# A change to a kernel

A Trainium2 kernel in Tile. Each change is traced through the code before it is run; then its result is given, and at the end why.

## The inputs

From the reference program:

~~~python
D_MODEL = 2048
BATCH = 1
SEQ = 256
DEPTH = 1
DEC_BATCH = 8
DEC_SEQ = 8
PAST_LEN = 2048
PAGE_SIZE = 128
MIX_WIDTH = D_MODEL
RET_HEADS = 4
RET_DK = MIX_WIDTH // (4 * RET_HEADS)
RET_DV = 2 * RET_DK
RET_CHUNK = 128
NSA_HEADS = 8
NSA_KV_HEADS = 2
NSA_HD = MIX_WIDTH // (2 * NSA_HEADS)
NSA_GROUP = NSA_HEADS // NSA_KV_HEADS
CMP_BLOCK = 32
CMP_STRIDE = 16
CMP_HIDDEN = 2 * NSA_HD
SLC_BLOCK = 64
N_SELECT = 16
WINDOW = 512
NSA_QBLOCK = 32
N_BRANCH = 3
D_FF = ((8 * D_MODEL // 3 + 255) // 256) * 256
ROPE_THETA = 10000.0
LN_EPS = 1e-5
ALPHA = (2.0 * DEPTH) ** 0.25
BETA = (8.0 * DEPTH) ** -0.25
RET_Q = RET_HEADS * RET_DK
RET_V = RET_HEADS * RET_DV
NSA_Q = NSA_HEADS * NSA_HD
NSA_KV = NSA_KV_HEADS * NSA_HD
kernel_name = 'hymba_retnet_nsa_macaron_decoder'
F32 = jnp.float32
_first_inputs = setup_inputs
_narrow_inputs = setup_inputs
~~~

The reference program's inputs, by name, type and shape:

~~~text
x_prompt: float32 [1, 256, 2048]
x_sample: float32 [8, 8, 2048]
state_ret: float32 [1, 8, 4, 128, 256]
cache_nsa_kv: float32 [1, 160, 128, 4, 2, 128]
cache_win: float32 [1, 8, 512, 2, 2, 128]
page_table: int32 [8, 16]
ffn1_w_up: float32 [1, 2048, 11264]
ffn1_w_down: float32 [1, 5632, 2048]
ln1_g: float32 [1, 2048]
ln1_b: float32 [1, 2048]
w_in: float32 [1, 2048, 5656]
w_out: float32 [1, 2048, 2048]
ret_gn_g: float32 [1, 1024]
ret_gn_b: float32 [1, 1024]
cmp_pos_k: float32 [1, 32, 128]
cmp_w1_k: float32 [1, 32, 128, 256]
cmp_w2_k: float32 [1, 256, 128]
cmp_pos_v: float32 [1, 32, 128]
cmp_w1_v: float32 [1, 32, 128, 256]
cmp_w2_v: float32 [1, 256, 128]
ln2_g: float32 [1, 2048]
ln2_b: float32 [1, 2048]
ffn2_w_up: float32 [1, 2048, 11264]
ffn2_w_down: float32 [1, 5632, 2048]
ln3_g: float32 [1, 2048]
ln3_b: float32 [1, 2048]
~~~

## The kernel

This version passes the check below. Parts that the changes do not touch are left out, as marked.

~~~python
import math
import numpy as np
import concourse.bass as bass
import concourse.tile as tile
from concourse import mybir
F32 = mybir.dt.float32
F32R = mybir.dt.float32r
I32 = mybir.dt.int32
AF = mybir.ActivationFunctionType
ALU = mybir.AluOpType
AX = mybir.AxisListType
D = 2048
KT = 16
NT = 320
DFF = 5632
FT = 44
ALPHA = 2.0 ** 0.25
EPS = 1e-5
NEG = -1.0e30
SCALE = 128.0 ** -0.5
PAST = 2048
NTMP = 5
def pack_cols(w, groups):
    k = w.shape[0]
    out = []
    for g in groups:
        cols = np.concatenate([w[:, a:b] for a, b in g], axis=1)
        out.append(cols.reshape(k // 256, 2, 128, cols.shape[1]).transpose(0, 2, 1, 3))
    a = np.stack(out)
    return np.ascontiguousarray(a.reshape(-1, 128, 2 * a.shape[-1]))
# ... lines 31 to 34 left out
def host_inputs(x_prompt, x_sample, state_ret, cache_nsa_kv, cache_win, page_table,
# ... lines 36 to 41 left out
    m["xT"] = c(x.T.reshape(KT, 128, NT).transpose(1, 0, 2))
    m["vecs"] = c(np.concatenate([vec_tiles(v[0]) for v in (
        ln1_g, ln1_b, ln2_g, ln2_b, ln3_g, ln3_b, ret_gn_g, ret_gn_b)], axis=1))
    m["wup1"] = pack_cols(ffn1_w_up[0], up_groups())
# ... lines 46 to 54 stand in the diff
    for n, w1, w2 in (("k", cmp_w1_k, cmp_w2_k), ("v", cmp_w1_v, cmp_w2_v)):
        m["cw1" + n] = c(w1[0].reshape(2, 8, 2, 128, 256).transpose(1, 3, 2, 0, 4).reshape(8, 128, 1024))
        m["cw2" + n] = c(w2[0].reshape(2, 128, 128).transpose(1, 0, 2))
    m["cpos"] = c(np.stack([cmp_pos_k[0].T, cmp_pos_v[0].T], axis=1))
    pool = cache_nsa_kv[0]
    for i, n in ((0, "pkc"), (1, "pvc")):
# ... lines 61 to 68 stand in the diff
    m.update(constants())
    return m
def constants():
# ... lines 72 to 75 left out
    cos, sin = np.cos(ang).astype(f), np.sin(ang).astype(f)
    ct, st = np.concatenate([cos, cos]), np.concatenate([-sin, sin])
    p = np.arange(128)
    tri = np.where(p[None, :] <= p[:, None], 0.0, NEG)
    cm = np.full((128, 2, 2, 16, 2), NEG)
    for qt in range(2):
        for kv in range(2):
            for n in range(15):
                cm[:, qt, kv, n, kv] = np.where(16 * n + 31 <= 128 * qt + p, 0.0, NEG)
    cs = np.zeros((128, 128))
# ... lines 86 to 88 left out
    wm = np.where(np.arange(8)[None, :] > i[:, None], 0.0, NEG)
    t16 = np.arange(16)
    mn = np.where((t16[None, :] // 8 == bl[:, None]) & (t16[None, :] % 8 <= i[:, None]), 0.0, NEG)
    n = np.arange(127)[:, None]
    k = np.arange(32)[None, :]
    cover = np.zeros((128, 32))
    cover[:127] = np.clip(np.minimum(n * 16 + 32, (k + 1) * 64) - np.maximum(n * 16, k * 64), 0, None) / 32
    head = (p // 32 % 2) * 4 + p // 8 % 4
    hm = np.zeros((128, 8, 3))
    hm[p, head] = 1.0
    selt = np.zeros((128, 4, 128))
    for g in range(4):
# ... lines 101 to 107 stand in the diff
    dms = np.zeros((128, 4, 64))
# ... lines 109 to 123 left out
    c2 = [dmt, dms, dec, sdp, sds, own, selx]
# ... lines 125 to 138 stand in the diff
        self.n += 1
        return self.sb.tile(shape, dt, name=f"{tag}_{self.n}", tag=tag, bufs=bufs)
    def p(self, tag, bufs=1):
        self.n += 1
        return self.ps.tile([128, 512], F32, name=f"{tag}_{self.n}", tag=tag, bufs=bufs)
# ... lines 144 to 146 left out
    def mm3(self, out, wh, wl, xh, xl, start, stop, us=0.136):
# ... lines 148 to 151 left out
        self.clock += 3 * us
    def split(self, hi, lo, src):
# ... lines 154 to 184 stand in the diff
        self.raws, self.halves = {}, {}
    def w_load(self):
        r = self.t([128, 1024], "raw", bufs=4)
        self.nc.sync.dma_start(out=r, in_=self.wq[self.n_dma])
        self.raws[self.n_dma] = r
# ... lines 190 to 212 left out
    def sweep(self, nkt, rhs, evac, pre=None, order=(0, 1, 2, 3)):
        acc = [None] * 4
        nch = nkt // 2
        for c in range(nch):
            wh, wl = self.w_next()
            if pre:
                pre(c)
            for j in range(4):
                if c == 0:
                    acc[j] = self.p(f"m{j}")
                for k in range(2):
                    kt = 2 * c + k
                    xh, xl = rhs(kt)
                    o = k * 512 + order[j] * 128
                    self.mm3(acc[j][:, :NT], wh[:, o:o + 128], wl[:, o:o + 128], xh, xl, kt == 0, kt == nkt - 1)
                if c == nch - 1:
                    evac(j, acc[j][:, :NT])
                yield
    def start(self):
        self.xh, self.xl = [None] * KT, [None] * KT
        raw = [self.t([128, 6, NT], f"G{5 + i}") for i in range(3)]
# ... lines 234 to 242 left out
        for kt in (2 * q, 2 * q + 1):
# ... lines 244 to 258 left out
    def ffn_up(self, pre=None, hook=None):
# ... lines 260 to 265 left out
            def evac(j, ps):
                if j % 2 == 0:
                    st["a"] = self.t([128, NT], "t", bufs=NTMP)
                    nc.scalar.activation(st["a"], ps, AF.Silu)
                else:
                    i, r = self.g_slot(2 * s + j // 2)
                    if self.g[i] is None:
                        self.g[i] = self.t([128, 6 if i < 6 else 4, NT], f"G{i}")
                    nc.vector.tensor_tensor(self.g[i][:, r], st["a"], ps, op=ALU.mult)
            yield from self.sweep(KT, self.x_rhs, evac, pre if s == 0 else None, (0, 2, 1, 3))
    def ffn_down(self, coef, hook=None):
# ... lines 277 to 290 left out
        for sw in range(4):
            def rhs(kt):
                i, r = self.g_slot(kt)
                return rg[sw, i][0][:, r], rg[sw, i][1][:, r]
            def pre(c):
                part(22 * sw + c + 2)
# ... lines 297 to 308 stand in the diff
            t1 = self.t([128, NT], "t", bufs=NTMP)
            nc.scalar.activation(t1, self.xl[m].bitcast(F32), AF.Copy, scale=coef)
            d = self.t([128, NT], f"xl{m}")
            nc.vector.scalar_tensor_tensor(d, self.xh[m].bitcast(F32), coef, t1, op0=ALU.mult, op1=ALU.add)
            self.d[m] = d
            yield 0.8
    def ln_accumulate(self, m):
        nc = self.nc
        sq = self.t([128, NT], "t", bufs=NTMP)
# ... lines 318 to 324 stand in the diff
            nc.gpsimd.tensor_tensor(self.acc_d, self.acc_d, self.d[m], op=ALU.add)
# ... lines 326 to 331 stand in the diff
        elif j == 3:
            self.spawn(self.ln_shift(), 2.0)
    def ln_shift(self):
# ... lines 335 to 340 left out
        pc = self.p("x0")
        self.mm(pc[:, :NT], self.ones, s, True, True, 0.54)
        nc.scalar.activation(self.shift, pc[:, :NT], AF.Copy, scale=0.5)
# ... lines 344 to 349 stand in the diff
    def ln_stats(self, eps, ta, tb):
# ... lines 351 to 375 left out
        for step in range(KT + 2):
# ... lines 377 to 388 left out
    def constants(self):
# ... lines 390 to 396 left out
        nc.sync.dma_start(out=self.vecs, in_=self.I["vecs"])
        self.ident = self.t([128, 128], "ident")
# ... lines 399 to 404 stand in the diff
        for n in "kv":
            w = self.t([128, 2, 128], f"cw2{n}")
# ... lines 407 to 422 stand in the diff
    def pages(self, outs, name, b, j):
        a = b * 16 + j
        _, at = self.nc.values_load_multi_w_load_instructions(
            self.pts[0:1, a:a + len(outs)], engines=(mybir.EngineType.SP,), min_val=0, max_val=159,
# ... lines 427 to 432 stand in the diff
        return r
    def cw_split(self, i, r):
        tl = self.t([128, 2, 1024], f"G{i}", F32R)
        self.split(tl[:, 0], tl[:, 1], r)
        self.cw[i] = tl
    def cx_load(self, kb, parts=(0, 1, 2, 3)):
        kind, b = divmod(kb, 8)
# ... lines 440 to 462 left out
        raw = {}
# ... lines 464 to 511 left out
        nc.scalar.activation(u, u, AF.Tanh, scale=math.sqrt(2.0 / math.pi))
# ... lines 513 to 515 left out
        pc = self.posc[:, 2 * kind:2 * kind + 2]
# ... lines 517 to 525 left out
        po = self.p("x0" if 8 * kind + b == 15 else f"m{2 + b % 2}")
# ... lines 527 to 538 left out
    def rope(self, ps, dst, scale=None):
        nc = self.nc
        sw = self.t([128, NT], "t", bufs=NTMP)
        sc = 1.0 if scale is None else scale
# ... lines 543 to 545 left out
        nc.vector.scalar_tensor_tensor(t1, ps, sc, self.k_ct, op0=ALU.mult, op1=ALU.mult)
        nc.gpsimd.tensor_tensor(sw, sw, self.k_st, op=ALU.mult)
        nc.gpsimd.tensor_tensor(dst, t1, sw, op=ALU.add)
    def nsa_storage(self):
# ... lines 550 to 552 left out
        self.vn = self.t([128, 2048], "G4")
# ... lines 554 to 558 left out
        self.grow = m[:, 1520:1532].rearrange("p (g r) -> p g r", g=4)
        self.oc = m[:, 1532:2044].rearrange("p (g d) -> p g d", g=4)
        v = self.vn
# ... lines 562 to 567 stand in the diff
    def kcp(self, v):
# ... lines 569 to 575 left out
    def w_in_nsa(self):
        nc = self.nc
        def evac_q(kv):
            def f(j, ps):
                self.rope(ps, self.q_of(4 * kv + j))
                if j == 3:
                    src = self.Q[kv][:, 0:1280].rearrange("p (h t) -> p h t", h=4)[:, :, 256:320]
                    for b in range(8):
                        nc.gpsimd.tensor_copy(self.qs[:, 2 * b + kv].rearrange("p (h i) -> p h i", h=4),
                                              src[:, :, 8 * b:8 * b + 8])
            return f
# ... lines 587 to 592 left out
        def evac_slc(j, ps):
            dst = self.ks(j) if j < 2 else self.kvt[:, 2 + j]
            if j < 2:
                self.rope(ps, dst)
# ... lines 597 to 602 stand in the diff
                self.rope(ps, dst)
# ... lines 604 to 625 stand in the diff
        for c in range(2):
            wh, wl = self.w_next()
            for k in range(8):
                kt = 8 * c + k
# ... lines 630 to 647 left out
        po = self.p("x3")
# ... lines 649 to 651 left out
        hm = self.k_hm
        for g in range(4):
            nc.vector.tensor_tensor(tm[:, 24 * g:24 * g + 24], po[:, 32 * g:32 * g + 24], hm, op=ALU.mult)
        self.gates_done = True
        nc.vector.tensor_reduce(self.grow, tm[:, 0:96].rearrange("p (g h r) -> p g r h", g=4, h=8),
                                axis=AX.X, op=ALU.add)
    def v_natural(self):
        nc = self.nc
        src = [self.kvt[:, 4], self.kvt[:, 5], self.vwt[:, 0], self.vwt[:, 1]]
        for tt in range(3):
            n = 128 if tt < 2 else 64
            pt = self.p("x3")
            for c in range(4):
                nc.tensor.transpose(pt[:n, 128 * c:128 * c + 128], src[c][:, 128 * tt:128 * tt + n], self.ident)
            self.clock += 0.44
            if tt < 2:
                nc.scalar.activation(self.vnat[:, tt].rearrange("p c d -> p (c d)"), pt, AF.Copy)
            else:
                nc.scalar.activation(self.vnew[0:64].rearrange("p c d -> p (c d)"), pt[0:64, 0:256], AF.Copy)
                nc.vector.tensor_copy(self.vnew[64:128].rearrange("p c d -> p (c d)"), pt[0:64, 256:512])
            yield 1.5
# ... lines 673 to 678 stand in the diff
        for kind in range(2):
            for v in range(2):
                src = self.kvt[:, 2 * kind + v, 0:256].rearrange("p (n s) -> p s n", s=16)
# ... lines 682 to 709 stand in the diff
            yield 1.0
            pf = self.p("x3")
# ... lines 712 to 714 left out
            for f in range(2):
                pc = self.posc[:, 2 * kind + f:2 * kind + f + 1]
# ... lines 717 to 720 left out
            po = self.p("x3")
# ... lines 722 to 732 left out
        self.pc_done = True
    def small(self):
        return self.t([128, 8], "sc", bufs=16)
    def coltile(self, ps, c, lhs, rhs, start, stop, us):
        for j in range(4):
            self.mm(ps[32 * j:32 * j + 32, c], lhs(j), rhs(j // 2, j % 2), start, stop, us)
    def softmax(self, s, sc, gate, parts=None):
        nc = self.nc
        nc.vector.tensor_reduce(sc[:, 1:2], s, axis=AX.X, op=ALU.max, negate=True)
        nc.scalar.activation(s, s, AF.Exp, bias=sc[:, 1:2], accum_out=sc[:, 2:3])
        nc.vector.reciprocal(sc[:, 0:1], sc[:, 2:3])
# ... lines 744 to 800 stand in the diff
            an = a[:, 0:30].rearrange("p (n o) -> p n o", o=1).broadcast_to([128, 30, 30])
# ... lines 802 to 811 left out
            nc.vector.tensor_tensor(r0, r0, r1, op=ALU.add)
            yield 0.8
            nc.vector.tensor_reduce(a[:, 32:62], r0, axis=AX.X, op=ALU.add)
# ... lines 815 to 847 stand in the diff
            nc.scalar.activation(sw[:, 8:512], px[:, 8:512], AF.Copy, scale=SCALE)
            nc.vector.scalar_tensor_tensor(sw[:, 512:528], pn[:, 16:32], SCALE, mn, op0=ALU.mult, op1=ALU.add)
# ... lines 850 to 858 stand in the diff
                    px.rearrange("p (k r) -> p k r", r=64), SCALE,
                    self.bm[:, g, 8 * c:8 * c + 8].rearrange("p (k o) -> p k o", o=1).broadcast_to([128, 8, 64]),
                    op0=ALU.mult, op1=ALU.add)
                if c == 0:
                    self.softmax(sw[:, :528], scw, self.grow[:, g, 2:3])
                    nc.vector.tensor_scalar(sw[:, :528], sw[:, :528], scw[:, 0:1], None, op0=ALU.mult)
                yield 1.0
# ... lines 866 to 884 stand in the diff
                if c % 2:
# ... lines 886 to 889 left out
                for k in range(n):
                    rhs = (lambda b, v: self.vnew[:, v]) if c == 5 else (lambda b, v: vt[:, b, k, 128 * v:128 * v + 128])
                    self.coltile(po, slice(0, 128), lambda j: pt[:, 128 * k + 32 * j:128 * k + 32 * j + 32],
# ... lines 893 to 905 stand in the diff
            yield 0.5
        self.b_done = True
    def w_in_ret(self):
        nc = self.nc
# ... lines 910 to 916 stand in the diff
        def evac_k(j, ps):
            if j == 0:
                self.until(lambda: self.pc_done and self.vn_done)
# ... lines 920 to 925 left out
            def f(j, ps):
                if half == 0 and j == 0:
                    self.R3 = self.t([128, 2, 1024], "r1")
                t = self.t([128, NT], "t", bufs=NTMP)
                nc.scalar.activation(t, ps, AF.Copy)
                self.spawn(self.rv_natural(4 * half + j, t), 1.0)
            return f
        def evac_g(half):
            def f(j, ps):
                nc.scalar.activation(self.rg[4 * half + j], ps, AF.Silu)
            return f
        yield from self.sweep(KT, self.x_rhs, evac_q)
        yield from self.sweep(KT, self.x_rhs, evac_k)
        yield from self.sweep(KT, self.x_rhs, evac_v(0))
        yield from self.sweep(KT, self.x_rhs, evac_v(1))
        self.until(lambda: self.b_done)
# ... lines 942 to 950 stand in the diff
        for tt in range(3):
            n = 128 if tt < 2 else 64
            nc.tensor.transpose(pt[:n, 128 * tt:128 * tt + 128], t[:, 128 * tt:128 * tt + n], self.ident)
# ... lines 954 to 958 left out
    def mixed_storage(self):
        ma = self.t([128, 6, NT], "r0", F32R)
        mb = self.t([128, 6, NT], "r2", F32R)
        mc = self.t([128, 4, NT], "r3", F32R)
        self.mh, self.ml = [None] * 16, [None] * 16
        for h in range(8):
# ... lines 965 to 971 stand in the diff
    def prompt(self, heads, slot):
        nc = self.nc
        s = self.pb[:, 544 * slot:544 * slot + 544]
        pt = self.pb[:, 1088:1728] if slot == 0 else self.vn[:, 1408:2048]
        xa, xo = f"x{slot}", f"x{2 + slot}"
        for h in [a + b for a in (heads[0], heads[1]) for b in (0, 2)]:
            v = h // 4
            q = self.q_of(h)
            po = self.p(xo)
# ... lines 981 to 1035 left out
            self.split(self.mh[8 + h][:, 0:256], self.ml[8 + h][:, 0:256], po[:, 0:256])
            yield 0.5
# ... lines 1038 to 1043 stand in the diff
            n = 128 if tt < 2 else 64
            pt = self.p("x3")
            for h in range(4):
                nc.tensor.transpose(pt[:n, 128 * h:128 * h + 128], self.rk[h][:, 128 * tt:128 * tt + n], self.ident)
            self.clock += 0.44
            dec = self.k_sdp if tt < 2 else self.k_sds
            for h in range(4):
# ... lines 1051 to 1064 stand in the diff
        o = w[:, 1152:1792].rearrange("p (e t) -> p e t", e=2)
        s1 = w[:, 1792:2048]
        nc.gpsimd.memset(at[64:128, 256:320], 0.0)
        xa, xb = f"x{slot}", f"x{2 + slot}"
# ... lines 1069 to 1075 stand in the diff
            px = self.p(xa)
            for c in range(2):
# ... lines 1078 to 1134 left out
            pb = self.p(xb)
# ... lines 1136 to 1141 left out
            for e in range(2):
                i = 2 * h + e
                nc.vector.tensor_tensor(o[:, e], o[:, e], std, op=ALU.mult)
# ... lines 1145 to 1166 stand in the diff
                self.mm(pb[:, 0:256], self.km[b // 4][:, b % 4, 128 * h:128 * h + 128], self.rv2[:, 256 * h:256 * h + 256], True, True, 0.43)
# ... lines 1168 to 1178 stand in the diff
        yield 3.0
        yield from self.ln_tiles(0)
# ... lines 1181 to 1194 left out
    def all(self, upto=None):
# ... lines 1196 to 1202 stand in the diff
        self.start()
        self.main(self.ffn_up(self.start_pre, self.window_copy))
        self.cw, self.cwr = [None] * 8, {}
        self.main(self.ffn_down(2 * ALPHA, self.down1_hook))
        self.kc = self.t([128, 8, 2, 128], "K0")
# ... lines 1208 to 1223 stand in the diff
        tiles = self.ln_tiles(32)
        for _ in range(4):
            next(tiles)
        self.main(st)
        self.drain()
        def pre(c):
            for _ in range(3):
                next(tiles, None)
        self.main(self.ffn_up(pre))
        self.main(self.ffn_down(2 * ALPHA))
        self.drain()
        self.ln_stats(1, "x0", "x1")
        for step in range(KT + 1):
            if step < KT:
                self.ln_scale(step)
            if step:
# ... lines 1240 to 1253 stand in the diff
    y = r["y"].transpose(2, 1, 0).reshape(NT, D)
    kv = r["kvo"].reshape(6, 2, 128, NT)
    pk = kv[:, :, :, :256].transpose(3, 0, 1, 2)
    sk = kv[:, :, :, 256:].reshape(6, 2, 128, 8, 8).transpose(3, 4, 0, 1, 2)
    c = np.ascontiguousarray
    win = np.concatenate([r["wold"].reshape(8, 504, 2, 2, 128), sk[:, :, 4:]], axis=1)
# ... lines 1260 to 1264 left out
def build(nc, tc, I, O, upto=None):
    with tc.tile_pool(name="sb", bufs=1) as sb, \
            tc.tile_pool(name="ps", bufs=1, space=bass.MemoryType.PSUM) as ps, tc.manual_schedule():
# ... lines 1268 to 1273 left out
    I = {k: nc.dram_tensor(k, a.shape, mybir.dt.from_np(a.dtype), kind="ExternalInput").ap() for k, a in arrays.items()}
# ... lines 1275 to 1278 left out
~~~

## The check

Each version is built for the chip and then run in the instruction-level simulator with its race detector on. The run must end, and the outputs must be finite and agree with the reference within bounds. A version can fail by a data race, a semaphore race, a deadlock, NaN or inf, wrong values, a read of memory that it has not written, or a refusal by the build. The simulator fills memory that was never written with NaN and refuses most reads of bytes that still belong to an earlier tile. Tile gives a tile its slot at its first write; tiles of one tag take their slots in the order in which the code first writes them, while other ready work may be reordered; a deadlock over slots is found when the kernel is built. The race detector takes semaphore waits and drains, with what follows from them, as order. Queue order serves between TensorE's matmuls and transposes, except in the row-tile case below; on another engine it does not order a compute instruction's write after an earlier compute instruction's read, whatever the distance. It also counts as data races, when nothing orders them, two engines on one PSUM bank and 32-partition quadrant, reads included; two matmuls from different row tiles of one tiling mode into one bank and quadrant; and two Pool instructions in which different Q7 cores both read or both write the same 16 partitions, the cores being counted from each operand's start partition. A wait on an engine's compute instruction covers its earlier compute instructions. Most reads of SBUF or PSUM bytes last written under another tensor's name are refused, padding included.

## Change 1, to the kernel above

~~~diff
--- before.py
+++ after.py
@@ -46,9 +46,10 @@
     m["wdn1"] = pack_cols(ffn1_w_down[0], [[(s * 512, s * 512 + 512)] for s in range(4)])
     m["wup2"] = pack_cols(ffn2_w_up[0], up_groups())
     m["wdn2"] = pack_cols(ffn2_w_down[0], [[(s * 512, s * 512 + 512)] for s in range(4)])
-    m["wout"] = pack_cols(w_out[0], [[(i * 512, i * 512 + 512)] for i in range(4)])
+    m["wout"] = c(np.concatenate([pack_cols(w, [[(i * 512, i * 512 + 512)] for i in range(4)])
+                                  for w in (w_out[0][1024:], w_out[0][:1024])]))
     win = w_in[0]
-    m["win_nsa"] = pack_cols(win, [[(i, i + 512)] for i in (3072, 3584, 4096, 4608, 5120)])
+    m["win_nsa"] = pack_cols(win, [[(i, i + 512)] for i in (5120, 4608, 3072, 3584, 4096)])
     m["win_ret"] = pack_cols(win, [[(i, i + 512)] for i in range(0, 3072, 512)])
     gate = win[:, 5656 - 128:].reshape(2, 8, 128, 128).transpose(0, 2, 1, 3)
     m["win_gate"] = c(gate.reshape(2, 128, 1024))
@@ -61,8 +62,9 @@
         a = pool[:, :, i].reshape(-1, 8, 16, 2, 128)
         m[n] = c(a.transpose(0, 4, 2, 1, 3).reshape(-1, 128, 256))
     m["pks"] = c(pool[:, :, 2].transpose(0, 3, 2, 1).reshape(-1, 128, 256))
-    m["pvs"] = c(pool[:, :, 3].reshape(-1, 128, 256))
+    m["pvs"] = c(pool[:, :, 3].reshape(-1, 1024))
     m["ptab"] = c(page_table.reshape(1, 128))
+    m["ptabv"] = c(np.repeat(page_table.T, 8, axis=0))
     m["cwin"] = c(cache_win[0].reshape(8, 512, 512))
     m["wkt"] = c(cache_win[0][:, :, 0].transpose(0, 3, 2, 1).reshape(8, 128, 1024))
     m["st"] = c(state_ret[0].transpose(1, 2, 0, 3))
@@ -101,7 +103,8 @@
         selt[(2 * g + bl) * 8 + i, g, p] = 1.0
     sum4 = np.tile(np.eye(32), (4, 1))
     idx30 = np.tile(np.arange(30.0), (128, 1))
-    c1 = [ct, st, tri, cm, cs, wm, mn, cover, hm, sum4, selt, idx30]
+    roff = (p[:, None] % 8) * 4 + np.arange(4)[None, :]
+    c1 = [ct, st, tri, cm, cs, wm, mn, cover, hm, sum4, selt, idx30, roff]
     lg = np.log1p(-np.exp2(f(-5.0) - np.arange(4, dtype=f)))
     dm = np.where(p[None, :] >= p[:, None], 1.0, 0.0)
     dmt = np.stack([dm * np.exp(lg[h] * np.maximum(p[None, :] - p[:, None], 0)) for h in range(4)], 1)
@@ -125,14 +128,15 @@
     def cat(parts):
         return np.ascontiguousarray(np.concatenate([np.asarray(x).reshape(128, -1) for x in parts], axis=1).astype(f))
     return {"c1": cat(c1), "c2": cat(c2), "ident": np.eye(128, dtype=f)}
-C1 = dict(ct=320, st=320, tri=128, cm=128, cs=128, wm=8, mn=16, cover=32, hm=24, sum4=32, selt=512, idx30=30)
+C1 = dict(ct=320, st=320, tri=128, cm=128, cs=128, wm=8, mn=16, cover=32, hm=24, sum4=32, selt=512, idx30=30, roff=4)
 C2 = dict(dmt=512, dms=256, dec=544, sdp=4, sds=4, own=8, selx=128)
 LG = [math.log1p(-2.0 ** (-5.0 - h)) for h in range(4)]
 class Builder:
     def __init__(self, nc, tc, I, O, sb, ps):
         self.nc, self.tc, self.I, self.O, self.sb, self.ps = nc, tc, I, O, sb, ps
         self.clock = 0.0
-        self.kn_done = self.gates_done = self.pc_done = self.a_done = self.b_done = self.vn_done = False
+        self.kn_done = self.gates_done = self.pc_done = self.b_done = self.vn_done = False
+        self.a_count = 0
         self.bg = []
         self.n = 0
     def t(self, shape, tag, dt=F32, bufs=1):
@@ -154,31 +158,33 @@
         self.nc.scalar.activation(hi, src, AF.Copy)
         self.nc.vector.tensor_tensor(lo, src, hi.bitcast(F32), op=ALU.subtract)
     def spawn(self, gen, delay=0.0):
-        self.bg.append([self.clock + delay, gen])
-    def tick(self, limit=1):
-        done = 0
-        for task in list(self.bg):
-            if task[0] <= self.clock:
+        self.bg.append([self.clock + delay, gen, None])
+    def ready(self):
+        return [a for a in self.bg if a[2] is None or a[2]()]
+    def tick(self, limit=2):
+        for task in self.ready():
+            if task[0] <= self.clock and limit:
                 self.step(task)
-                done += 1
-                if done >= limit:
-                    break
+                limit -= 1
     def step(self, task):
+        self.bg.remove(task)
         try:
             d = next(task[1])
-            task[0] = self.clock + (d or 0.0)
-            self.bg.remove(task)
-            self.bg.append(task)
         except StopIteration:
-            self.bg.remove(task)
-    def drain(self):
-        while self.bg:
-            task = min(self.bg, key=lambda a: a[0])
+            return
+        task[2] = d if callable(d) else None
+        task[0] = self.clock + (0.0 if callable(d) else d)
+        self.bg.append(task)
+    def until(self, cond):
+        while not cond():
+            task = min(self.ready(), key=lambda a: a[0])
             self.clock = max(self.clock, task[0])
             self.step(task)
-    def main(self, gen, limit=1):
+    def drain(self):
+        self.until(lambda: not self.bg)
+    def main(self, gen):
         for _ in gen:
-            self.tick(limit)
+            self.tick()
     def wstream(self, aps):
         self.wq, self.n_dma, self.n_split, self.n_used = aps, 0, 0, 0
         self.w_limit, self.ahead = 0, 2
@@ -297,12 +303,14 @@
                 if hook and sw == 3:
                     hook(c)
             yield from self.sweep(FT, rhs, lambda j, ps: self.ln_evac(sw, j, ps), pre)
-    def ln_begin(self, coef):
+    def ln_begin(self, coef, spawn=True):
         ln = self.t([128, 3, NT], "ln")
         self.acc_d, self.acc_q, self.shift = ln[:, 0], ln[:, 1], ln[:, 2]
         self.d = [None] * KT
         self.ln_last = []
-        self.spawn(self.ln_residual(coef))
+        self.ln_first, self.ln_shifted = True, False
+        if spawn:
+            self.spawn(self.ln_residual(coef))
     def ln_residual(self, coef):
         nc = self.nc
         for m in range(KT):
@@ -318,7 +326,8 @@
         nc.scalar.activation(sq, self.d[m], AF.Square)
         if m >= 12:
             self.ln_last.append((self.d[m], sq))
-        elif m == 0:
+        elif self.ln_first:
+            self.ln_first = False
             nc.gpsimd.tensor_copy(self.acc_d, self.d[m])
             nc.gpsimd.tensor_copy(self.acc_q, sq)
         else:
@@ -326,6 +335,8 @@
             nc.gpsimd.tensor_tensor(self.acc_q, self.acc_q, sq, op=ALU.add)
     def ln_evac(self, sw, j, ps):
         m = 4 * sw + j
+        if sw:
+            self.until(lambda: self.ln_shifted)
         self.nc.vector.tensor_tensor(self.d[m], self.d[m], ps, op=ALU.add)
         if sw:
             self.ln_accumulate(m)
@@ -344,6 +355,8 @@
         yield 1.0
         for m in list(range(4, KT)) + list(range(4)):
             nc.vector.tensor_tensor(self.d[m], self.d[m], self.shift, op=ALU.subtract)
+            if m == KT - 1:
+                self.ln_shifted = True
             if m < 4:
                 self.ln_accumulate(m)
             yield 0.8
@@ -399,6 +412,8 @@
         nc.sync.dma_start(out=self.ident, in_=self.I["ident"])
         self.pts = self.t([1, 128], "pts", I32)
         nc.sync.dma_start(out=self.pts, in_=self.I["ptab"])
+        self.ptv = self.t([128, 8], "ptv", I32)
+        nc.sync.dma_start(out=self.ptv, in_=self.I["ptabv"])
         self.cpos = self.t([128, 2, 32], "cpos")
         nc.sync.dma_start(out=self.cpos, in_=self.I["cpos"])
         self.cw2 = []
@@ -407,16 +422,14 @@
             nc.sync.dma_start(out=w, in_=self.I["cw2" + n])
             self.cw2.append(w)
         self.posc = self.t([128, 4], "posc")
-    def mixer_constants(self):
-        for tag, unit, names in (("c1", "G5", C1), ("c2", "G6", C2)):
-            n = sum(names.values())
-            tl = self.t([128, 2048], unit)
-            self.nc.sync.dma_start(out=tl[:, :n], in_=self.I[tag])
-            o = 0
-            for k, w in names.items():
-                setattr(self, "k_" + k, tl[:, o:o + w])
-                o += w
-        self.bm = tl[:, 1536:1664].rearrange("p (g n) -> p g n", g=4)
+    def table(self, name, names, tag):
+        n = sum(names.values())
+        tl = self.t([128, 2048], tag)
+        self.nc.sync.dma_start(out=tl[:, :n], in_=self.I[name])
+        o = 0
+        for k, w in names.items():
+            setattr(self, "k_" + k, tl[:, o:o + w])
+            o += w
     def chunks(self, name):
         a = self.I[name]
         return [a[i] for i in range(a.shape[0])]
@@ -427,6 +440,14 @@
             skip_runtime_bounds_check_because="a page table holds pages of the pool")
         for out, v in zip(outs, at):
             self.nc.sync.dma_start(out=out, in_=self.I[name][bass.ds(v, 1)].rearrange("o p f -> (o p) f"))
+    def value_rows(self):
+        nc = self.nc
+        f = self.t([128, NT], "t", bufs=NTMP)
+        nc.vector.tensor_copy(f[:, 0:8], self.ptv)
+        nc.vector.tensor_scalar(f[:, 8:16], f[:, 0:8], 32.0, None, op0=ALU.mult)
+        self.vrow = self.t([128, 8, 4], "vrow", I32)
+        for c in range(4):
+            nc.vector.tensor_scalar(self.vrow[:, :, c], f[:, 8:16], self.k_roff[:, c:c + 1], None, op0=ALU.add)
     def cw_load(self, kind, i, tag):
         r = self.t([128, 1024], tag)
         self.nc.sync.dma_start(out=r, in_=self.I["cw1" + "kv"[kind]][i])
@@ -562,6 +583,7 @@
         self.vnat = v[:, 0:1024].rearrange("p (t c d) -> p t c d", t=2, c=4)
         self.vnew = v[:, 1024:1280].rearrange("p (v d) -> p v d", v=2)
         self.vcp = v[:, 1280:1408]
+        self.bm = v[:, 1408:1536].rearrange("p (g n) -> p g n", g=4)
         self.nc.gpsimd.memset(self.vcp, 0.0)
     def q_of(self, h):
         return self.Q[h // 4][:, 320 * (h % 4):320 * (h % 4) + 320]
@@ -597,6 +619,8 @@
             else:
                 nc.scalar.activation(dst, ps, AF.Copy)
             self.kv_out(4 + j, dst)
+            if j == 3:
+                self.spawn(self.v_natural(), 2.0)
         def evac_win(j, ps):
             dst = self.kw(j) if j < 2 else self.vwt[:, j - 2]
             if j < 2:
@@ -604,22 +628,21 @@
             else:
                 nc.scalar.activation(dst, ps, AF.Copy)
             self.kv_out(8 + j, dst)
-            if j == 3:
-                self.spawn(self.v_natural(), 2.0)
-        first = self.sweep(KT, self.x_rhs, evac_q(0))
+        first = self.sweep(KT, self.x_rhs, evac_win)
         for _ in range(4):
             next(first)
             yield
         self.drain()
         self.ahead = 2
         yield from first
+        yield from self.sweep(KT, self.x_rhs, evac_slc)
+        yield from self.sweep(KT, self.x_rhs, evac_q(0))
         yield from self.sweep(KT, self.x_rhs, evac_q(1))
         yield from self.gates()
-        self.spawn(self.sample(), 3.0)
+        self.spawn(self.select(), 3.0)
+        self.spawn(self.sample(), 4.0)
         yield from self.sweep(KT, self.x_rhs, evac_cmp)
         self.spawn(self.prompt_compress(), 3.0)
-        yield from self.sweep(KT, self.x_rhs, evac_slc)
-        yield from self.sweep(KT, self.x_rhs, evac_win)
     def gates(self):
         nc = self.nc
         ps = self.p("m0")[:, :NT]
@@ -673,6 +696,7 @@
         self.vn_done = True
     def prompt_compress(self):
         nc = self.nc
+        yield lambda: self.a_count == 4
         wk = self.t([128, 2048], "r1")
         xp = wk[:, 0:1088].rearrange("p (k s c) -> p k s c", k=2, s=16)
         nc.gpsimd.memset(xp[:, :, :, 32:34], 0.0)
@@ -682,28 +706,26 @@
                 dst = xp[:, kind, :, 0:32].rearrange("p s (n u) -> p s n u", u=2)[:, :, :, v]
                 nc.vector.tensor_copy(dst, src)
         yield 2.0
+        stage = self.t([128, 2, 1024], "G6")
         def load(n):
-            raw = self.t([128, 2, 1024], ("G7", "r2")[n % 2])
-            i = 2 * (n % 4)
-            nc.sync.dma_start(out=raw, in_=self.I["cw1" + "kv"[n // 4]][i:i + 2].rearrange("c p f -> p c f"))
+            raw = stage[:, n % 2]
+            nc.sync.dma_start(out=raw, in_=self.I["cw1" + "kv"[n // 8]][n % 8])
             return raw
         raws = [load(0), load(1)]
         yield 4.0
         for kind in range(2):
             ph = self.p("x3")
-            for q in range(4):
+            for i in range(8):
                 raw = raws.pop(0)
-                for s4 in range(4):
-                    s = 4 * q + s4
+                for s2 in range(2):
+                    s = 2 * i + s2
                     for r in range(2):
                         j = (2 * s + r) % 4
-                        o = ((s % 2) * 2 + r) * 256
+                        o = (s2 * 2 + r) * 256
                         self.mm(ph[32 * j:32 * j + 32, 0:256], xp[:, kind, s, 2 * r:2 * r + 32],
-                                raw[:, s4 // 2, o:o + 256], s < 2, s >= 14, 0.127)
-                    if s4 % 2:
-                        yield 0.5
-                if 4 * kind + q < 6:
-                    raws.append(load(4 * kind + q + 2))
+                                raw[:, o:o + 256], s < 2, s >= 14, 0.127)
+                if 8 * kind + i < 14:
+                    raws.append(load(8 * kind + i + 2))
                 yield 1.5
             h4 = wk[:, 1088:1344]
             nc.scalar.activation(h4, ph[:, 0:256], AF.Copy)
@@ -744,57 +766,64 @@
         if gate is not None:
             nc.vector.tensor_tensor(sc[:, 0:1], sc[:, 0:1], gate, op=ALU.mult)
     def kv_load(self, g, i):
-        tl = self.t([128, 2048], ("r2", "r3", "K1")[(10 * g + i) % 3])
+        nc = self.nc
+        if self.a_count == 4 and len(self.ring) == 2:
+            self.ring.insert(0, "K1")
+        tl = self.t([128, 2048], self.ring[0])
+        self.ring.append(self.ring.pop(0))
         if i == 0:
             tl = tl.rearrange("p (b v n) -> p b v n", b=2, v=2)
             for b in range(2):
-                self.nc.sync.dma_start(out=tl[:, b].rearrange("p v n -> p (v n)"), in_=self.I["wkt"][2 * g + b])
+                nc.sync.dma_start(out=tl[:, b].rearrange("p v n -> p (v n)"), in_=self.I["wkt"][2 * g + b])
         elif i == 5:
             tl = tl.rearrange("p (b t f) -> p b t f", b=2, t=4)
             for b in range(2):
-                self.nc.sync.dma_start(out=tl[:, b], in_=self.I["cwin"][2 * g + b][:, 256:512].rearrange("(t p) f -> p t f", p=128))
+                nc.sync.dma_start(out=tl[:, b], in_=self.I["cwin"][2 * g + b][:, 256:512].rearrange("(t p) f -> p t f", p=128))
+        elif i < 5:
+            tl = tl.rearrange("p (b t f) -> p b t f", b=2, t=4)
+            for b in range(2):
+                self.pages([tl[:, b, k] for k in range(4)], "pks", 2 * g + b, 4 * (i - 1))
         else:
+            for b in range(2):
+                nc.gpsimd.indirect_dma_start(
+                    out=tl[:, 1024 * b:1024 * b + 1024], out_offset=None, in_=self.I["pvs"],
+                    in_offset=bass.IndirectOffsetOnAxis(ap=self.vrow[:, 2 * g + b, i - 6:i - 5], axis=0))
             tl = tl.rearrange("p (b t f) -> p b t f", b=2, t=4)
-            q = (i - 1) % 5
-            for b in range(2):
-                self.pages([tl[:, b, k] for k in range(4)], "pks" if i < 5 else "pvs", 2 * g + b, 4 * q)
         return tl
-    def sample(self):
-        nc = self.nc
+    def select(self):
+        nc = self.nc
+        yield lambda: self.gates_done and self.vn_done
+        wk = self.t([128, 2048], "r1")
+        rk = wk[:, 0:1800].rearrange("p (u m) -> p u m", u=2)
+        a = wk[:, 1800:1864]
+        s, pc = self.vn[:, 1536:1664], self.vn[:, 1664:1952]
         for g in range(4):
             b0 = 2 * g
             q = lambda j: self.qs[:, 4 * g + j]
-            px = self.p("x0")
+            px = self.p("x3")
             self.coltile(px, slice(0, 128), q, lambda b, v: self.kc[:, b0 + b, v], True, True, 0.081)
             yield 0.5
-            s = self.t([128, NT], "t", bufs=NTMP)
             sc = self.small()
-            nc.vector.scalar_tensor_tensor(s[:, :128], px[:, :128], SCALE, self.k_cs, op0=ALU.mult, op1=ALU.add)
-            self.softmax(s[:, :128], sc, None)
-            nc.vector.tensor_scalar(s[:, :128], s[:, :128], sc[:, 0:1], None, op0=ALU.mult)
+            nc.vector.scalar_tensor_tensor(s, px[:, :128], SCALE, self.k_cs, op0=ALU.mult, op1=ALU.add)
+            self.softmax(s, sc, None)
+            nc.vector.tensor_scalar(s, s, sc[:, 0:1], None, op0=ALU.mult)
             yield 4.0
-            px = self.p("x1")
-            nc.tensor.transpose(px[:, :128], s[:, :128], self.ident)
+            px = self.p("x3")
+            nc.tensor.transpose(px[:, :128], s, self.ident)
             self.clock += 0.11
-            pc = self.t([128, NT], "t", bufs=NTMP)
             nc.scalar.activation(pc[:, :128], px[:, :128], AF.Copy)
             nc.vector.tensor_reduce(pc[:, 128:160], pc[:, :128].rearrange("p (j h i) -> p j i h", j=4, h=4),
                                     axis=AX.X, op=ALU.add)
             nc.vector.tensor_copy(pc[:, 160:288].rearrange("p (j h i) -> p j h i", j=4, h=4),
                                   pc[:, 128:160].rearrange("p (j o i) -> p j o i", j=4, o=1).broadcast_to([128, 4, 4, 8]))
             yield 3.0
-            px = self.p("x1")
+            px = self.p("x3")
             self.mm(px[:, 0:32], pc[:, 160:288], self.k_cover, True, True, 0.43)
-            po = self.p("x2")
-            self.coltile(po, slice(0, 128), lambda j: pc[:, 32 * j:32 * j + 32],
+            self.coltile(px, slice(128, 256), lambda j: pc[:, 32 * j:32 * j + 32],
                          lambda b, v: self.vc[:, b0 + b, 128 * v:128 * v + 128], True, True, 0.081)
             yield 0.5
-            while not self.gates_done:
-                yield 0.5
-            rk = self.t([128, 2, 900], "r0")
-            a = self.t([128, NT], "t", bufs=NTMP)
             nc.scalar.activation(a[:, 0:30], px[:, 1:31], AF.Copy)
-            nc.scalar.activation(self.oc[:, g], po[:, :128], AF.Copy, scale=self.grow[:, g, 0:1])
+            nc.scalar.activation(self.oc[:, g], px[:, 128:256], AF.Copy, scale=self.grow[:, g, 0:1])
             r0 = rk[:, 0].rearrange("p (n m) -> p n m", n=30)
             r1 = rk[:, 1].rearrange("p (n m) -> p n m", n=30)
             am = a[:, 0:30].rearrange("p (o m) -> p o m", o=1).broadcast_to([128, 30, 30])
@@ -815,33 +844,34 @@
             nc.gpsimd.memset(self.bm[:, g], 0.0)
             nc.vector.tensor_scalar(self.bm[:, g, 1:31], a[:, 32:62], 12.5, NEG, op0=ALU.is_gt, op1=ALU.mult)
             yield 0.8
-        self.a_done = True
-        while not self.pc_done:
-            yield 0.5
+            self.a_count = g + 1
+    def sample(self):
+        nc = self.nc
         ptr = self.ptr = self.t([128, 2048], "G7")
         self.osT = ptr[:, 1536:2048].rearrange("p (h t) -> p h t", h=8)
         kvq = []
         order = [(g, i) for g in range(4) for i in range(10)]
-        def feed(n):
-            while len(kvq) < n and order:
+        self.ring = ["r2", "r3"]
+        def feed():
+            while len(kvq) < (2 if self.a_count == 4 else 1) and order:
                 kvq.append(self.kv_load(*order.pop(0)))
-        feed(2)
-        yield 4.0
+        feed()
         slot = 0
         for g in range(4):
-            b0 = 2 * g
+            yield lambda: self.a_count > g
             q = lambda j: self.qs[:, 4 * g + j]
             gs = slice(256 + 16 * g, 272 + 16 * g)
-            sw = self.t([128, 640], "ln")
+            ln = self.t([128, 3 * NT], "ln")
+            sw, pnn, o = ln[:, 0:640], ln[:, 640:768], ln[:, 768:896]
             scw, scs = self.small(), self.small()
             s = self.t([128, 2080], "r0")
             kt = kvq.pop(0)
-            px = self.p("x0")
+            px = self.p("x1")
             self.coltile(px, slice(0, 512), q, lambda b, v: kt[:, b, v], True, True, 0.234)
-            pn = self.p("x1")
+            pn = self.p("x2")
             self.coltile(pn, slice(0, 16), q, lambda b, v: self.ks(v)[:, gs], True, True, 0.07)
             self.coltile(pn, slice(16, 32), q, lambda b, v: self.kw(v)[:, gs], True, True, 0.07)
-            feed(2)
+            feed()
             yield 0.5
             mn = self.k_mn
             nc.vector.scalar_tensor_tensor(sw[:, 0:8], px[:, 0:8], SCALE, self.k_wm, op0=ALU.mult, op1=ALU.add)
@@ -850,9 +880,9 @@
             nc.vector.scalar_tensor_tensor(s[:, 2048:2064], pn[:, 0:16], SCALE, mn, op0=ALU.mult, op1=ALU.add)
             for c in range(4):
                 kt = kvq.pop(0)
-                px = self.p(f"x{(c + 1) % 2}")
+                px = self.p(f"x{1 + c % 2}")
                 self.coltile(px, slice(0, 512), q, lambda b, v: kt[:, b, :, 128 * v:128 * v + 128], True, True, 0.234)
-                feed(2)
+                feed()
                 yield 0.5
                 nc.vector.scalar_tensor_tensor(
                     s[:, 512 * c:512 * c + 512].rearrange("p (k r) -> p k r", r=64),
@@ -866,19 +896,22 @@
             self.softmax(s[:, :2064], scs, self.grow[:, g, 1:2])
             nc.gpsimd.tensor_scalar(s[:, :512], s[:, :512], scs[:, 0:1], None, op0=ALU.mult)
             nc.vector.tensor_scalar(s[:, 512:2064], s[:, 512:2064], scs[:, 0:1], None, op0=ALU.mult)
-            pnn = self.t([128, NT], "t", bufs=NTMP)
-            nc.gpsimd.memset(pnn[:, :128], 0.0)
+            nc.gpsimd.memset(pnn, 0.0)
             nc.gpsimd.tensor_copy(pnn[:, 16 * g:16 * g + 16], s[:, 2048:2064])
             nc.gpsimd.tensor_copy(pnn[:, 64 + 16 * g:80 + 16 * g], sw[:, 512:528])
-            po = self.p("x2")
+            yield 5.0
+            po = self.p("x0")
             vt = kvq.pop(0)
-            feed(2)
+            feed()
             for c in range(6):
-                px = self.p(f"x{c % 2}")
+                px = self.p(f"x{1 + c % 2}")
                 n = 1 if c == 5 else 4
-                src = sw if c == 0 else (pnn if c == 5 else s[:, 512 * c - 512:512 * c])
                 for k in range(n):
-                    nc.tensor.transpose(px[:, 128 * k:128 * k + 128], src[:, 128 * k:128 * k + 128], self.ident)
+                    if 1 <= c < 5:
+                        src = s[:, 4 * c - 4 + k:2048:16]
+                    else:
+                        src = (sw, pnn)[c // 5][:, 128 * k:128 * k + 128]
+                    nc.tensor.transpose(px[:, 128 * k:128 * k + 128], src, self.ident)
                 self.clock += 0.11 * n
                 pt = ptr[:, 512 * slot:512 * slot + 512]
                 slot = (slot + 1) % 3
@@ -893,13 +926,12 @@
                                  rhs, c == 0 and k == 0, c == 5, 0.081)
                 if c < 4:
                     vt = kvq.pop(0)
-                    feed(2)
+                    feed()
                 yield 0.5
-            o = self.t([128, NT], "t", bufs=NTMP)
-            nc.vector.tensor_tensor(o[:, :128], po[:, :128], self.oc[:, g], op=ALU.add)
+            nc.vector.tensor_tensor(o, po[:, :128], self.oc[:, g], op=ALU.add)
             yield 1.0
-            px = self.p("x0")
-            nc.tensor.transpose(px[:, :128], o[:, :128], self.ident)
+            px = self.p("x1")
+            nc.tensor.transpose(px[:, :128], o, self.ident)
             self.clock += 0.11
             nc.scalar.activation(self.osT[:, :, 16 * g:16 * g + 16].rearrange("p h (b i) -> p b h i", b=2),
                                  px[:, :128].rearrange("p (b h i) -> p b h i", b=2, h=8), AF.Copy)
@@ -910,7 +942,7 @@
         kscale = 128.0 ** -0.5
         def evac_q(j, ps):
             if j == 0:
-                self.until(lambda: self.a_done)
+                self.until(lambda: self.a_count == 4)
                 self.R1 = self.t([128, 6, NT], "K0")
                 self.rq = [self.R1[:, h] for h in range(4)]
             self.rope(ps, self.rq[j])
@@ -942,9 +974,20 @@
         self.mixed_storage()
         self.spawn(self.prompt((0, 4), 0), 0.5)
         self.spawn(self.prompt((1, 5), 1), 2.0)
-        self.n_prompt = 2
+        self.spawn(self.k_natural())
+        self.spawn(self.retention((0, 2), 0))
+        self.spawn(self.retention((1, 3), 1), 1.0)
         yield from self.sweep(KT, self.x_rhs, evac_g(0))
-        yield from self.sweep(KT, self.x_rhs, evac_g(1))
+        self.ln_begin(ALPHA, False)
+        residual = self.ln_residual(ALPHA)
+        def pre(c):
+            if c:
+                next(residual)
+                next(residual)
+        yield from self.sweep(KT, self.x_rhs, evac_g(1), pre)
+        next(residual)
+        next(residual)
+        self.until(lambda: self.n_prompt == 0)
     def rv_natural(self, e, t):
         nc = self.nc
         pt = self.p("x3")
@@ -965,7 +1008,8 @@
             self.mh[8 + h] = ma[:, h] if h < 6 else mb[:, h - 6]
             self.ml[8 + h] = mb[:, 2 + h] if h < 4 else mc[:, h - 4]
             self.split(self.mh[8 + h][:, 256:320], self.ml[8 + h][:, 256:320], self.osT[:, h])
-        self.pb = self.t([128, 2048], "K1")
+        self.n_prompt, self.n_ret = 2, 2
+        self.pb = self.t([128, 2048], "G6")
         ptr = self.ptr
         self.rg = [ptr[:, 320 * i:320 * i + 320] for i in range(4)]
         self.rg += [self.R2[:, 1664:1984], self.pb[:, 1728:2048], ptr[:, 1536:1856], self.misc[:, 1532:1852]]
@@ -1038,6 +1082,9 @@
         self.n_prompt -= 1
     def k_natural(self):
         nc = self.nc
+        yield lambda: self.n_prompt == 0
+        self.table("c2", C2, "G5")
+        yield 2.0
         self.kn = self.pb[:, 0:1536].rearrange("p (t c) -> p t c", t=3)
         nc.gpsimd.memset(self.kn[64:128, 2], 0.0)
         for tt in range(3):
@@ -1051,14 +1098,14 @@
                 nc.scalar.activation(self.kn[:n, tt, 128 * h:128 * h + 128], pt[:n, 128 * h:128 * h + 128], AF.Copy,
                                      scale=dec[:n, h:h + 1])
             yield 1.0
+        self.kn_done = True
     def state_load(self, h, tag):
         tl = self.t([128, 8, 256], tag)
         self.nc.sync.dma_start(out=tl, in_=self.I["st"][h])
         return tl
     def retention(self, heads, slot):
         nc = self.nc
-        while self.n_prompt or not self.kn_done:
-            yield 0.5
+        yield lambda: self.kn_done
         w = self.t([128, 2048], f"G{slot}")
         at, qd = w[:, 0:320], w[:, 320:640]
         xs = [w[:, 640:896], w[:, 896:1152]]
@@ -1069,7 +1116,7 @@
         dmt = self.k_dmt.rearrange("p (h i) -> p h i", h=4)
         dms = self.k_dms.rearrange("p (h i) -> p h i", h=4)
         dec = self.k_dec.rearrange("p (h i) -> p h i", h=4)
-        tag = f"G{4 + slot}"
+        tag = ("G4", "K1")[slot]
         sin = self.state_load(heads[0], tag)
         for h in heads:
             q, k = self.rq[h], self.rk[h]
@@ -1145,22 +1192,22 @@
                 y = self.t([128, NT], "t", bufs=NTMP)
                 nc.scalar.activation(y, o[:, e], AF.Identity, bias=self.vecs[:, 104 + i:105 + i], scale=self.vecs[:, 96 + i:97 + i])
                 nc.gpsimd.tensor_tensor(y, y, self.rg[i], op=ALU.mult)
-                while self.d[8 + i] is None:
-                    yield 0.5
+                yield lambda: self.d[8 + i] is not None
                 self.mh[i] = self.t([128, NT], f"xh{i}", F32R)
                 self.ml[i] = self.t([128, NT], f"xh{8 + i}", F32R)
                 self.split(self.mh[i], self.ml[i], y)
                 yield 1.0
+        self.n_ret -= 1
     def states_keys(self):
         self.km = [self.t([128, 4, 512], f"G{i}") for i in range(2)]
         for b in range(8):
             self.nc.gpsimd.tensor_scalar(self.km[b // 4][:, b % 4], self.kn[:, 2], self.k_own[:, b:b + 1], None, op0=ALU.mult)
             yield 3.0
-        self.sin = [self.state_load(h, f"G{4 + h}") for h in range(2)]
+        self.sin = [self.state_load(h, ("G4", "K1")[h]) for h in range(2)]
     def states(self):
         nc = self.nc
         for h in range(4):
-            sin = self.sin[h] if h < 2 else self.state_load(h, f"G{2 + h}")
+            sin = self.sin[h] if h < 2 else self.state_load(h, ("G4", "K1")[h - 2])
             yield 1.0
             for b in range(8):
                 pb = self.p(f"x{2 + b % 2}")
@@ -1168,11 +1215,6 @@
                 nc.vector.scalar_tensor_tensor(sin[:, b], sin[:, b], math.exp(8.0 * LG[h]), pb[:, 0:256], op0=ALU.mult, op1=ALU.add)
                 yield 0.4
             nc.sync.dma_start(out=self.O["rss"][h], in_=sin)
-    def until(self, cond):
-        while not cond():
-            task = min(self.bg, key=lambda a: a[0])
-            self.clock = max(self.clock, task[0])
-            self.step(task)
     def ln1_task(self):
         yield 3.0
         self.ln_stats(1, "m0", "m1")
@@ -1196,7 +1238,7 @@
         nc = self.nc
         names = ("wup1", "wdn1", "win_nsa", "win_gate", "win_ret", "wout", "wup2", "wdn2")
         lists = {n: self.chunks(n) for n in names}
-        q = lists["wup1"] + lists["wdn1"] + lists["win_nsa"][:16] + lists["win_gate"] + lists["win_nsa"][16:]
+        q = lists["wup1"] + lists["wdn1"] + lists["win_nsa"][:32] + lists["win_gate"] + lists["win_nsa"][32:]
         q = q + lists["win_ret"] + lists["wout"] + lists["wup2"] + lists["wdn2"]
         self.wstream(q)
         self.w_limit = 176 + 88
@@ -1208,16 +1250,11 @@
         self.spawn(self.ln1_task())
         self.main(self.compress())
         self.nsa_storage()
-        self.mixer_constants()
+        self.table("c1", C1, "G5")
+        self.value_rows()
         self.main(self.w_in_nsa())
         self.main(self.w_in_ret())
-        self.ln_begin(ALPHA)
-        self.spawn(self.k_natural_task())
-        self.spawn(self.retention((0, 2), 0))
-        self.spawn(self.retention((1, 3), 1), 1.0)
-        self.drain()
-        self.spawn(self.states_keys())
-        self.main(self.sweep_out())
+        self.main(self.w_out())
         self.drain()
         self.ln_stats(0, "x0", "x1")
         st = self.states()
@@ -1240,14 +1277,18 @@
                 m = step - 1
                 self.ln_affine(m, 64, self.d[m])
                 nc.sync.dma_start(out=self.O["y"][:, m], in_=self.d[m])
-    def k_natural_task(self):
-        while self.n_prompt:
-            yield 0.5
-        yield from self.k_natural()
-        self.kn_done = True
-    def sweep_out(self):
+    def w_out(self):
+        def evac(sw):
+            def f(j, ps):
+                m = 4 * sw + j
+                self.nc.vector.tensor_tensor(self.d[m], self.d[m], ps, op=ALU.add)
+            return f
         for sw in range(4):
-            yield from self.sweep(KT, lambda kt: (self.mh[kt], self.ml[kt]), lambda j, ps: self.ln_evac(sw, j, ps))
+            yield from self.sweep(8, lambda kt: (self.mh[8 + kt], self.ml[8 + kt]), evac(sw))
+        self.until(lambda: self.n_ret == 0)
+        self.spawn(self.states_keys())
+        for sw in range(4):
+            yield from self.sweep(8, lambda kt: (self.mh[kt], self.ml[kt]), lambda j, ps: self.ln_evac(sw, j, ps))
 def outputs():
     return {"y": (128, KT, NT), "rsp": (128, 4, 256), "rss": (4, 128, 8, 256), "kvo": (12, 128, NT), "wold": (8, 504, 512)}
 def results(r):
~~~

### Trace

1. Inventory.
- Host: `wout` packed as rows 1024: then rows :1024; `win_nsa` group order changed; `pvs` becomes (-1,1024); new `ptabv`; `roff` added to c1.
- Builder: `a_done` becomes `a_count`. Tasks may yield a callable condition; `tick` runs two tasks; `until` and `drain` skip blocked ones.
- LN: `ln_first`, `ln_shifted`, and `ln_begin(spawn=False)`.
- Tables: `ptv`, `vrow`; c1 in G5 early, c2 in G5 later; `bm` moves into `vn` (G4).
- `w_in_nsa`: order win, slc, q0, q1, gates, cmp. `sample` splits into `select` (r1, x3, vn) and `sample` (r0, ring, G7, ln, x0 to x2).
- `prompt_compress` stages in G6. `pb` goes to G6, and state tiles to G4/K1.
- `w_in_ret` starts retention and the residual early. `w_out` makes two K-half passes.

2. Do the weight orders match the sweeps? `win_nsa` has 8 chunks per group: win 5120, slc 4608, q0 3072, q1 3584 fill [:32], then the gate, then cmp 4096. This is the call order. For `wout`, K=1024 gives 4 chunks per group and 16 per half. `sweep(8, ...)` has `nch=4`, so the first 16 chunks meet `mh[8+kt]` and the next 16 meet `mh[kt]`. The two match.

3. Does the value gather fetch the tokens that the transposes expect? A page is 128·256 floats, or 32 rows of 1024. Partition p holds page p//8, and the row is 32·page + 4(p%8) + c, so its tokens are 16p + 4c + k.
The source `s[:, 4 * c - 4 + k:2048:16]` gives columns 16p + 4(c-1) + k, and i-6 runs 0..3 as c runs 1..4. First: c=1,k=0 gives 0,16,...,2032. Last: c=4,k=3 gives 15,...,2047, which is 128 columns. The largest row is 159·32+31 = 5119, exact in fp32. `ptabv` is (16,8) repeated to (128,8). The c1 width is 1678+4 = 1682, under 2048. `vrow` is written for all c before any gather. The indirect DMA is on gpsimd, the issuing engine that the Trainium skill's DMA page gives for indirect transfers.

4. Can the K/V ring hand out a live slot? With `a_count<4` the queue holds one. A=r2 is popped, its coltile is written, then `feed` takes B=r3. B is popped and read, then C=r2, after A's readers. In the value loop `vt=pop` (say r3), and `feed` takes r2, whose i=4 reads are already in the code. At c=0 r3 is read, then r2 is popped and r3 refilled.
When `a_count` becomes 4, the ring goes from [other, T1] to [K1, other, T1]. Two loads take K1 and other, and T1 is reused only after its coltile. K1 held `vc`, by the order of use, and its last printed read is `select` at g=3, before `a_count` = 4. The last gathers run the same cycle, so no allocation precedes a pending read.

5. Is bank x3 shared by interleaved tasks? `select` holds px over `yield 0.5`. `v_natural` must be finished (`vn_done`), and `gate_rows` must have read its x3 tiles (`gates_done`). `prompt_compress` waits for `a_count == 4`. `rv_natural` comes only after evac_k's `until(pc_done)`. `sample` uses x0 for po and x1/x2 for px and pn; at c=0 x1 is taken after both px and pn have been read. No overlap there.

6. Does the joint bank use in `select` spoil data? `px[:,0:32]` is a full-column matmul and `px[:,128:256]` is four column tiles, all starting. The Trainium skill's PSUM page says a start clears bits, not data, over bank × quadrant; neither output accumulates later. Row tiles are the same (K=128), so queue order serves. Both are read by ACT afterwards.

7. Are the moved scratch views disjoint? In `vn`: vnew to 1280, vcp to 1408, bm 1408:1536, s 1536:1664, pc 1664:1952. The ln tile of 960: sw :640, pnn :768, o :896. In r1: rk 1800, a 1800:1864. `bm` is completely written (memset, then 1:31) before `a_count = g + 1`, and `sample` waits on it. Prompt slot 1 reuses vn 1408: only after `b_done`.

8. Does `prompt_compress` index correctly? Chunk i holds s=2i, 2i+1 with offset (s2·2+r)·256. Loads: 0 and 1 first, then n+2 while 8·kind+i < 14, so 2..15; 16 pops. The half n%2 is rewritten after its matmuls. Starts at s<2 hit j=0..3 once each. It closes.

9. Does c2 in G5 overwrite live c1 entries, or come too late? `k_natural` loads it after `n_prompt == 0`; rope, sample and prompt are then written. The printed users of sdp, dmt, dms, dec and own come after it. The use of `selx` is in lines left out; no printed line reads it early.

10. Can the early residual clobber x? `pre(c)` for c≥1 handles m=2(c-1) and 2(c-1)+1, which chunk c-1 consumed in the last x sweep. Fourteen calls plus two give m=0..15. `d` takes xl{m} after t1 has read xl[m]. The mh tiles on xh{i} and xh{8+i} wait for `d[8+i]`, set after both reads. The order holds.

11. Could retention run too early? It reads `rg[i]` before the `d` test, and before `ln_begin` `self.d` may still be the old list. It needs `kn_done`, which needs eight prompt heads, a 2.0 delay and three steps. Two sweeps give about 64 yields at 0.82. `rg[4]` also needs a whole retention head first. An early y would come only if the prompts ended within roughly half of that time. The prompt's steps are left out; the following `until(n_prompt == 0)` suggests that they outlast the sweeps. Not refuted by arithmetic, merely unlikely.

12. Is `until` ever left with no ready task? For `n_ret`: k_natural, then retention, are ready. For `a_count`: select. For `pc_done`: prompt_compress. `step` adds d without `or 0.0`, so a bare yield in a background task would fail; every printed task yields a number or a lambda. `ln_tiles` is left out.

13. LN order: m≥4 is added only after `ln_shifted`, set at m=15; `ln_first` serves whichever accumulate is first. Tiles 0..3 are accumulated in `ln_shift`, and `drain` finishes it. In `w_out` the first pass merely adds to d, and d is complete from step 10. `states_keys` follows `n_ret == 0`, so G0, G1, G4 and K1 are free.

14. Weighing: no printed line gives a certain fault. The riskiest new access is retention's `rg`/y use against the running sweep; `yield lambda: self.kn_done` together with the long prompts closes it in practice. The ring and the gather close exactly. The forecast is a pass, with residual doubt over timing and unseen yields.

Verdict before the run: it passes the check (chance of passing: 67 in 100).

### Result

The version passed the check.

## Why change 1 passed

A near version read memory that it had not written, or went out of bounds:

~~~text
RuntimeError: Attempt to read data for sbuf tensor ln_1928_18065 (id: 1634) accessed memory that's potentially conflicting with
  - ln_1792_16954 (line 144, 
~~~

From that version to this one:

~~~diff
--- before.py
+++ after.py
@@ -309,4 +309,5 @@
         self.d = [None] * KT
         self.ln_last = []
+        self.ln_first, self.ln_shifted = True, False
         if spawn:
             self.spawn(self.ln_residual(coef))
@@ -326,5 +327,6 @@
         if m >= 12:
             self.ln_last.append((self.d[m], sq))
-        elif m == 0:
+        elif self.ln_first:
+            self.ln_first = False
             nc.gpsimd.tensor_copy(self.acc_d, self.d[m])
             nc.gpsimd.tensor_copy(self.acc_q, sq)
@@ -334,4 +336,6 @@
     def ln_evac(self, sw, j, ps):
         m = 4 * sw + j
+        if sw:
+            self.until(lambda: self.ln_shifted)
         self.nc.vector.tensor_tensor(self.d[m], self.d[m], ps, op=ALU.add)
         if sw:
@@ -352,4 +356,6 @@
         for m in list(range(4, KT)) + list(range(4)):
             nc.vector.tensor_tensor(self.d[m], self.d[m], self.shift, op=ALU.subtract)
+            if m == KT - 1:
+                self.ln_shifted = True
             if m < 4:
                 self.ln_accumulate(m)
~~~

The fragile place is the LN accumulator in the second K-half of `w_out`. Its sweeps have 4 chunks, 0.816 of clock per `j`. After `ln_evac` spawns `ln_shift` with delay 2.0, tile 4 is evacuated 13 groups later, at about 10.6. `ln_shift` visits `list(range(4, KT)) + list(range(4))`, so tile 0 comes after at least 2.0 + 1.0 + 12·0.8 = 12.6. Tile 4 is therefore accumulated first.

In the near version only `elif m == 0` copies into `acc_d` and `acc_q`; tile 4 would go to the Pool add, which reads them unwritten under the new `ln` tile. The message fits: a read of `ln_1928_18065` met bytes of `ln_1792_16954`, likely `sample`'s last `ln` tile, since tag `ln` has one slot. The stated check decides it: most reads of bytes last written under another tensor's name are refused, this Pool add's among them.

`elif self.ln_first:` makes whichever tile comes first do the copy. `self.until(lambda: self.ln_shifted)` additionally holds evacuations until tiles 4 to 15 are shifted; which line alone would suffice was not run.

The kernel before the change carried `elif m == 0` safely because its sweeps were longer: tile 4 came after 29 groups (23.7) in `sweep_out`, and 85 (69.4) in `ffn_down`.

The trace in hindsight. The forecast was right. Step 13 decided it: "`ln_first` serves whichever accumulate is first", together with the wait on `ln_shifted`. It did not time the shorter sweeps against `ln_shift`, and step 14 named retention's `rg` read as riskiest instead; the near version's run points to the accumulator. Step 11 rested on left-out prompt lines and a guess that the prompts outlast the sweeps; step 4 guessed that K1 held `vc`, and step 12 left `ln_tiles` open. The pass does not confirm those guesses themselves; it shows that no slot deadlock, early `rg` read or bare yield stopped the build or the simulator run. It settles nothing about the chip.

To carry over. When a change shortens the loop between spawning a background task and its consumers, re-time which of them makes the first write to a shared accumulator. An initialisation tied to a fixed index holds only while that index really comes first.
